# A change to a kernel

A Trainium2 kernel in Tile. Each change is traced through the code before it is run; then its result is given, and at the end why.

## The inputs

From the reference program:

~~~python
D_MODEL = 1024
BATCH = 1
SEQ = 256
DEPTH = 2
RET_HEADS = 4
RET_DK = 128
RET_DV = 256
RET_QK = RET_HEADS * RET_DK
RET_V = RET_HEADS * RET_DV
RET_CHUNK = 128
ROPE_BASE = 10000.0
SB_HEADS = 8
SB_DH = 64
SB_W = SB_HEADS * SB_DH
SB_BLOCK = 128
FF = ((8 * D_MODEL + 3 * 256 - 1) // (3 * 256)) * 256
NORM_EPS = 1e-6
IN_SPLITS = (RET_QK, RET_QK, RET_V, RET_V, SB_W, SB_W, SB_W, D_MODEL, D_MODEL)
IN_COLS = sum(IN_SPLITS)
CHUNK = 64
Q_BLOCK = 128
HEAD_DIM = 64
ROPE_DIM = HEAD_DIM // 4
ROPE_THETA = 500000.0
RMS_EPS = 1e-6
A_HEADS = D_MODEL // (2 * HEAD_DIM)
A_WIDTH = A_HEADS * HEAD_DIM
B_HEADS = D_MODEL // (4 * HEAD_DIM)
B_QK_WIDTH = B_HEADS * 2 * HEAD_DIM
B_VDIM = 2 * HEAD_DIM
B_WIDTH = B_HEADS * B_VDIM
C_WIDTH = D_MODEL // 2
CONV_W = 3
D_HEADS = D_MODEL // (2 * HEAD_DIM)
D_WIDTH = D_HEADS * HEAD_DIM
D_LEFT_CHUNKS = 8
D_BAND = (D_LEFT_CHUNKS + 1) * CHUNK
REL_CLIP = 128
X_HEADS = 4
X_HEAD_DIM = D_MODEL // X_HEADS
N_MEM = 256
D_FF = 2816
def setup_inputs(seed=0):
    out = dict(first_inputs(seed))
    for name, value in second_inputs(seed + 1).items():
        if name != "x":
            out[name + "_2"] = value
    return out
def setup_inputs(seed=0):
    import zlib
    import numpy as np
    out = dict(_drawn_inputs(seed))
    spreads = {}
    factors = {'odd_qk_gains_2': 8.0, 'x_qk_gains_2': 6.222}
    for name, (base, spread) in spreads.items():
        noise = np.random.default_rng([zlib.crc32(name.encode()), seed]).standard_normal(out[name].shape)
        drawn = base * np.exp(spread * noise) if base else spread * noise
        out[name] = jnp.asarray(drawn.astype(out[name].dtype))
    for name, factor in factors.items():
        out[name] = (out[name] * factor).astype(out[name].dtype)
    return out
~~~

## The kernel

This version passes the check below. Parts that the changes do not touch are left out, as marked.

~~~python
import math
from contextlib import ExitStack
import numpy as np
import concourse.bass as bass
import concourse.tile as tile
from concourse import mybir
from concourse._compat import with_exitstack
F32 = mybir.dt.float32
F32R = mybir.dt.float32r
BF16 = mybir.dt.bfloat16
I32 = mybir.dt.int32
AF = mybir.ActivationFunctionType
# ... lines 13 to 15 left out
P = 128
D = 1024
S = 256
NT = S // P
KD = D // P
FF = 2816
KF = FF // P
# ... lines 23 to 37 left out
C_INV, C_COLS = 1280, 1288
# ... lines 39 to 72 left out
class Chunk:
    def __init__(self, w, k0, nk, c0, n, name):
        self.w, self.k0, self.nk, self.c0, self.n, self.name = w, k0, nk, c0, n, name
        self.raw, self.parts, self.left = None, [], 0
    def get(self, k):
        hk = self.nk // 2
        hi, lo = self.parts[k // hk]
        return hi[:, k % hk, :], lo[:, k % hk, :]
class Turned:
    def __init__(self, net, name):
        self.net, self.name, self.tiles = net, name, {}
    def group(self, g, n=4):
        if g not in self.tiles:
            self.tiles[g] = tuple(
                self.net.bp.tile([P, NT, n, P], F32R, tag="b4", name=f"{self.name}{g}{x}") for x in "HL"
            )
        return self.tiles[g]
    def put(self, src, t, g, n=4):
        hi, lo = self.group(g, n)
        self.net.blocks_T(src, f"{self.name}p{t}{g}", hi[:, t], lo[:, t])
    def lhs(self, t):
# ... lines 94 to 96 left out
class Unit:
    def __init__(self, chunk, t, emit):
        self.chunk, self.t, self.emit = chunk, t, emit
        self.before, self.mid, self.after = [], [], []
        chunk.left += 1
class Net:
    RAW, SUBS = 3, 8
    def __init__(self, ctx, tc, a):
# ... lines 105 to 107 left out
        self.wr = pool("wr", self.RAW)
        self.wh = pool("wh", self.SUBS)
        self.wl = pool("wl", self.SUBS)
# ... lines 111 to 113 left out
        self.sp = pool("sp", 6)
        self.acc = pool("acc", 4, space=PSUM)
        self.sd = pool("sd", 4, space=PSUM)
# ... lines 117 to 122 stand in the diff
        self.cst = self.cp.tile([P, C_COLS], F32, tag="cst", name="cst")
        self.ident = self.cst[:, C_ID:C_ID + P]
        self.ntri = self.cst[:, C_NTRI:C_NTRI + P]
        self.nones = self.cst[:, C_NONE:C_NONE + P]
        self.nj = self.cst[:, C_NJ:C_NJ + P]
        self.kmask = self.cst[:, C_KM:C_KM + 2 * P]
        self.cmask = self.cst[:, C_CM:C_CM + 2 * P]
        self.upper = self.cst[:, C_U:C_U + 2 * P]
        self.inv = self.cst[:, C_INV:C_INV + 8]
        self.half = self.cp.tile([P, 16], F32, tag="half", name="half")
        nc.vector.memset(self.half, -0.5)
# ... lines 134 to 142 stand in the diff
        return self.t2.tile(list(shape), dt, tag="t2", name=name)
    def small(self, name, n=16, dt=F32, tag="s16"):
        return self.sp.tile([P, n], dt, tag=tag, name=name)
    def bank(self, name, shape=(P, 512)):
        return self.sd.tile(list(shape), F32, tag="sd", name=name)
    def evac(self, out, in_):
        self.flip = (self.flip + 1) % 3
        if self.flip:
            self.nc.scalar.copy(out=out, in_=in_)
        else:
            self.nc.vector.tensor_copy(out=out, in_=in_)
    def split(self, src, hi, lo):
        nc = self.nc
        self.last_split = nc.scalar.copy(out=hi, in_=src)
        nc.vector.tensor_tensor(out=lo, in0=src, in1=hi.bitcast(F32), op=ALU.subtract)
    def pe_T(self, srcs, out):
        for i, s in enumerate(srcs):
            self.nc.tensor.transpose(out=out[:, i, :], in_=s, identity=self.ident)
    def blocks_T(self, src, name, hi, lo):
        n = hi.shape[1]
        pt = self.bank(name, (P, n, P))
        self.pe_T([src[:, i * P:(i + 1) * P] for i in range(n)], pt)
        self.split(pt, hi, lo)
# ... lines 166 to 172 left out
    def spawn(self, name, gen):
        self.sides.append((name, gen))
# ... lines 175 to 179 left out
                self.sides.remove(item)
    def need(self, *names):
        def run():
# ... lines 183 to 192 stand in the diff
                    out=c.raw,
# ... lines 194 to 216 stand in the diff
            while len(u.chunk.parts) < 2:
                self.prefetch(1)
            u.emit(u)
            for f in u.after:
                f()
# ... lines 222 to 231 stand in the diff
    @staticmethod
    def seq(nch, head, tail):
        head = min(head, nch)
        tail = min(tail, nch - head)
        return (
            [(c, t) for t in range(NT) for c in range(head)]
            + [(c, t) for c in range(head, nch - tail) for t in range(NT)]
            + [(c, t) for t in range(NT) for c in range(nch - tail, nch)]
        )
    def proj(self, lhs, w, K, groups, evac, name, head=0, tail=0):
        nc = self.nc
        chunks = []
        for gi, (c0, n) in enumerate(groups):
            nk = min(2048 // n // 2 * 2, K)
            while K % nk:
                nk -= 2
            chunks += [(gi, Chunk(w, k0, nk, c0, n, f"{name}w{gi}_{k0}")) for k0 in range(0, K, nk)]
        banks = {}
        def emit(u, gi):
            c, t = u.chunk, u.t
            pieces = [(j, min(512, c.n - j)) for j in range(0, c.n, 512)]
            if c.k0 == 0:
                banks[gi, t] = [
                    self.acc.tile([P, 512], F32, tag="acc", name=f"{name}b{gi}_{t}_{j}") for j, _ in pieces
                ]
            lh, ll = lhs(t)
            pbs = banks[gi, t]
            last = c.k0 + c.nk == K
            def mms(k, ps):
                rh, rl = c.get(k)
                kk = c.k0 + k
                for i, (l, r) in enumerate(((lh, rh), (lh, rl), (ll, rh))):
                    for j, m in ps:
                        nc.tensor.matmul(
                            pbs[j // 512][:, :m], l(kk), r[:, j:j + m],
                            start=(kk == 0 and i == 0), stop=(kk == K - 1 and i == 2),
                        )
            if last and len(pieces) > 1:
                steps = [[(k, [p]) for k in range(c.nk)] for p in pieces]
            else:
                ks = [(k, pieces) for k in range(c.nk)]
                steps = [ks[:c.nk // 2], ks[c.nk // 2:]]
            for x in steps[0]:
                mms(*x)
            for f in u.mid:
                f()
            for x in steps[1]:
                mms(*x)
            if last:
                evac(gi, t, banks.pop((gi, t)))
        return [
            Unit(chunks[c][1], t, lambda u, gi=chunks[c][0]: emit(u, gi))
            for c, t in self.seq(len(chunks), head, tail)
        ]
    def projB(self, rhs, w, groups, evac, name):
        nc = self.nc
        units = []
        for gi, c0 in enumerate(groups):
            ch = Chunk(w, 0, KD, c0, 2 * P, f"{name}w{gi}")
            box = {}
            def emit(u, gi=gi, ch=ch, box=box):
                j = u.t
                if j == 0:
                    box["b"] = self.acc.tile([P, 2, S], F32, tag="acc", name=f"{name}b{gi}")
                ob = box["b"][:, j, :]
                rh, rl = rhs()
                for k in range(KD):
                    if k == KD // 2:
                        for f in u.mid:
                            f()
                    wh, wl = ch.get(k)
                    js = slice(j * P, (j + 1) * P)
                    for i, (l, r) in enumerate(((wh, rh), (wh, rl), (wl, rh))):
                        nc.tensor.matmul(
                            ob, l[:, js], r(k), start=(k == 0 and i == 0), stop=(k == KD - 1 and i == 2)
                        )
                if j == 1:
                    evac(gi, box["b"])
            units += [Unit(ch, j, emit) for j in range(2)]
# ... lines 311 to 317 stand in the diff
        ss = self.small(f"{name}ss", 4, tag="nss")
        hn = self.b4(f"{name}n")
        for j in range(2):
            cs = slice(j * 512, (j + 1) * 512)
            yield j
            nc.scalar.activation(
                out=hn[:, cs], in_=src[:, cs], func=AF.Square, scale=1.0 / 32.0, accum_out=ss[:, j:j + 1]
# ... lines 325 to 328 left out
        self.norm_out = (hn, ss[:, 3:4])
    def norm_scale(self, src, hn, rs, gain):
        for j in range(2):
            cs = slice(j * 512, (j + 1) * 512)
# ... lines 333 to 341 stand in the diff
                if scale == 1.0:
                    nc.vector.tensor_tensor(out=hs, in0=pbs[j], in1=hs, op=ALU.add)
                else:
                    nc.vector.scalar_tensor_tensor(
                        out=hs, in0=pbs[j], scalar=scale, in1=hs, op0=ALU.mult, op1=ALU.add
                    )
                if not nxt:
                    nc.sync.dma_start(out=self.out[0, t * P:(t + 1) * P, j * 512:(j + 1) * 512], in_=hs)
# ... lines 350 to 357 stand in the diff
        groups, meta = [], []
        for c in range(0, FF, 512):
            n = min(512, FF - c)
            groups += [(c, n), (FF + c, n)]
            meta += [("g", c, n), ("u", c, n)]
        def evac(gi, t, pbs):
            kind, c, n = meta[gi]
            if kind == "g":
                sg[t] = self.tmp(f"{name}s{c}_{t}")
                nc.scalar.activation(out=sg[t][:, :n], in_=pbs[0][:, :n], func=AF.Silu)
                return
            s = sg.pop(t)
            nc.vector.tensor_tensor(out=s[:, :n], in0=pbs[0][:, :n], in1=s[:, :n], op=ALU.mult)
            def turn():
# ... lines 372 to 380 stand in the diff
        for t in range(NT):
            pt = self.bank(f"{name}p{t}", (P, 4, P))
            self.pe_T([srcs[t][:, i * P:(i + 1) * P] for i in range(4)], pt)
            self.evac(out[:, :, t * P:(t + 1) * P], pt)
# ... lines 385 to 391 left out
    def mixer1(self, l, box, nxt):
        nc, a = self.nc, self.a
        w = a["w_in"][l]
        nm = f"m{l}"
        st = {}
        def tables():
# ... lines 398 to 404 stand in the diff
                st[key] = make()
            return st[key]
        groups = [
# ... lines 408 to 410 left out
        def evac(gi, t, pbs):
            pb = pbs[0]
            if gi < 2:
                sqk = get(("sqk", t), lambda: self.b4(f"{nm}sqk{t}"))
                if gi == 0:
                    nc.scalar.activation(out=sqk[:, 0:512], in_=pb, func=AF.Copy, scale=0.125)
                else:
                    nc.vector.tensor_copy(out=sqk[:, 512:1024], in_=pb)
            elif gi == 2:
                nc.scalar.copy(out=get(("sv", t), lambda: self.tmp(f"{nm}sv{t}")), in_=pb)
                if t == 1:
                    self.spawn("stick", stick())
            elif gi < 5:
                rope(gi - 3, t, pb)
                if gi == 4 and t == 1:
                    self.spawn("ropeT", rope_T())
            elif gi < 7:
                rv = get(("rv", t), lambda: self.b4(f"{nm}rv{t}"))
                nc.scalar.copy(out=rv[:, (gi - 5) * 512:(gi - 4) * 512], in_=pb)
            elif gi < 9:
                rg = get(("rg", t), lambda: self.b4(f"{nm}rg{t}"))
                nc.scalar.activation(out=rg[:, (gi - 7) * 512:(gi - 6) * 512], in_=pb, func=AF.Silu)
                if gi == 8 and t == 1:
                    self.spawn("ret", ret())
            else:
# ... lines 436 to 438 left out
                nc.scalar.activation(out=gt, in_=pb, func=AF.Tanh, scale=0.5)
        def rope(which, t, pb):
            tab = st["tab"][t]
            rqk = get(("rqk", t), lambda: self.b4(f"{nm}rqk{t}"))
            o = rqk[:, which * 512:(which + 1) * 512]
            x = pb.rearrange("p (h two d) -> p h two d", two=2, d=64)
            m = self.tmp(f"{nm}rm{which}_{t}")
            m4 = m.rearrange("p (h two d) -> p h two d", two=2, d=64)
            nc.vector.tensor_tensor(
                out=o.rearrange("p (h c) -> p h c", c=128), in0=pb.rearrange("p (h c) -> p h c", c=128),
                in1=tab[:, 768:896].unsqueeze(1).to_broadcast([P, 4, 128]), op=ALU.mult,
            )
            for i in range(2):
                ss = tab[:, 896 + 64 * i:960 + 64 * i].unsqueeze(1).to_broadcast([P, 4, 64])
                nc.vector.tensor_tensor(out=m4[:, :, i, :], in0=x[:, :, 1 - i, :], in1=ss, op=ALU.mult)
            nc.gpsimd.tensor_tensor(out=o, in0=o, in1=m, op=ALU.add)
        def stick():
# ... lines 456 to 458 left out
            sqT = self.to_T([x[:, 0:512] for x in sqk], nm + "sqT")
            yield
            skT = self.to_T([x[:, 512:1024] for x in sqk], nm + "skT")
            yield
            sb = tuple(self.b4(f"{nm}sb{x}", F32R, (P, 4, S)) for x in "HL")
            st["sb"] = sb
            def scores(pr):
                zs, ab = [], self.b4(f"{nm}az{pr}", F32, (P, 2, 384))
                for i in range(2):
                    b = 64 * i
                    z = self.bank(f"{nm}z{pr}_{i}")
                    nc.tensor.matmul(
                        z[:, 0:256], skT[b:b + 64, pr, 0:128], sqT[b:b + 64, pr, 0:256], start=True, stop=True
                    )
                    nc.tensor.matmul(
                        z[:, 256:384], skT[b:b + 64, pr, 128:256], sqT[b:b + 64, pr, 128:256],
                        start=False, stop=True, skip_group_check=True,
                    )
                    zs.append(z)
                    nc.scalar.activation(out=ab[:, i, :], in_=z[:, 0:384], func=AF.Abs)
                nc.scalar.activation(out=ab, in_=ab, func=AF.Exp, scale=-1.0)
                nc.scalar.activation(out=ab, in_=ab, func=AF.Ln, bias=1.0)
                return zs, ab
            def soft(pr, zs, ab):
                for i in range(2):
                    nc.vector.scalar_tensor_tensor(
                        out=ab[:, i, :], in0=zs[i][:, 0:384], scalar=0.0, in1=ab[:, i, :], op0=ALU.max, op1=ALU.add
                    )
                self.below_diag(ab)
            def suffix(pr, zs, ab):
                ex = self.b4(f"{nm}ex{pr}", F32, (P, 2, 384))
                for i in range(2):
                    z = zs[i]
                    nc.tensor.matmul(z[:, 0:384], self.ntri, ab[:, i, :], start=False, stop=True, skip_group_check=True)
                    nc.tensor.matmul(
                        z[:, 128:256], self.nones, ab[:, i, 256:384], start=False, stop=True, skip_group_check=True
# ... lines 495 to 498 left out
            def pv(pr, ex):
                ob = self.bank(f"{nm}so{pr}", (P, S))
                for i in range(2):
                    b, hh = 64 * i, 2 * pr + i
# ... lines 503 to 507 left out
                self.split(ob, sb[0][:, pr, :], sb[1][:, pr, :])
            ex = None
            for pr in range(4):
                zs, ab = scores(pr)
# ... lines 512 to 526 left out
        def ret():
# ... lines 528 to 540 left out
            for pr in range(2):
# ... lines 542 to 554 left out
                for t in range(NT):
# ... lines 556 to 567 left out
                    for i in range(2):
                        hh = 2 * pr + i
                        nc.vector.bn_stats(out=bn[t][:, hh * 6:hh * 6 + 6], in_=o[:, i, :])
                        nc.vector.bn_aggr(out=mv[t][:, hh * 2:hh * 2 + 2], in_=bn[t][:, hh * 6:hh * 6 + 6])
                    hs = slice(2 * pr, 2 * pr + 2)
# ... lines 573 to 575 left out
                for t in range(NT):
                    yield
                    for i in range(2):
                        hh = 2 * pr + i
# ... lines 580 to 583 left out
                        nc.vector.scalar_tensor_tensor(
                            out=gsl, in0=ob[t][:, i, :], scalar=mv[t][:, 2 * hh:2 * hh + 1], in1=gsl,
                            op0=ALU.subtract, op1=ALU.mult,
                        )
                    todo.append((pr, t))
# ... lines 589 to 595 stand in the diff
            nc.vector.scalar_tensor_tensor(out=o, in0=o, scalar=1.0, in1=pbs[0], op0=ALU.add, op1=ALU.mult)
        so = self.proj(
            lambda t: tuple(lambda k, x=x: st["sb"][x][:, k, t * P:(t + 1) * P] for x in range(2)),
            a["w_sb_o"][l], 4, [(0, 512), (512, 512)], ev_so, nm + "so",
        )
        so[0].before.append(self.need("stick"))
        mT = Turned(self, f"{nm}mT")
        def ev_ro(gi, t, pbs):
# ... lines 604 to 606 left out
            def turn():
                yield
                mT.put(o, t, gi)
            self.spawn(f"merge{gi}{t}", turn())
        ro = self.proj(
            lambda t: st["retT"].lhs(t), a["w_ret_o"][l], KD, [(0, 512), (512, 512)], ev_ro, nm + "ro", tail=2,
        )
        ro[0].before.append(self.need("ret"))
        oo = self.out_proj(mT.lhs, a["w_out"][l], KD, 0.5, nxt, nm + "o")
        oo[4].before.append(self.need("merge10", "merge00"))
        oo[6].before.append(self.need("merge11", "merge01"))
        return units + so + ro + oo
# ... lines 619 to 630 stand in the diff
        nc.vector.tensor_copy(out=self.cols, in_=pt[:, 0:24])
        for c, s in ((0, 0.0625), (1, 0.0625), (4, 0.0625), (5, 0.0625), (8, -0.125), (10, -0.125)):
            nc.vector.tensor_scalar(
                out=self.cols[:, c:c + 1], in0=self.cols[:, c:c + 1], scalar1=s, scalar2=None, op0=ALU.mult
            )
# ... lines 636 to 651 stand in the diff
        nc.vector.tensor_reduce(out=ls[:, 0:2], in_=lj, axis=AX.X, op=ALU.add)
        nc.scalar.activation(out=ls[:, 0:2], in_=ls[:, 0:2], func=AF.Exp)
        nc.vector.tensor_tensor(out=ls[:, 2:3], in0=ls[:, 0:1], in1=ls[:, 1:2], op=ALU.subtract)
        nc.vector.tensor_scalar(
            out=ls[:, 3:4], in0=ls[:, 2:3], scalar1=lam_init, scalar2=-1.0, op0=ALU.add, op1=ALU.mult
        )
        nlam = ls[:, 3:4]
# ... lines 659 to 666 stand in the diff
            nc.vector.tensor_scalar(out=r, in0=self.inv, scalar1=pf, scalar2=None, op0=ALU.mult)
            nc.vector.tensor_scalar(
                out=k, in0=r, scalar1=1.0 / (2.0 * math.pi), scalar2=MAGIC, op0=ALU.mult, op1=ALU.add
            )
            nc.vector.tensor_scalar(out=k, in0=k, scalar1=MAGIC, scalar2=None, op0=ALU.subtract)
# ... lines 672 to 680 left out
            nc.vector.tensor_scalar(
                out=k, in0=k, scalar1=-1.0, scalar2=math.pi / 2.0, op0=ALU.mult, op1=ALU.add
# ... lines 683 to 685 left out
            cs.append(sc)
        self.even_consts = (bq, fb, sl, nlam, cs)
    def head_rms(self, x, nh, dh, name):
        nc = self.nc
        sq = self.b4(f"{name}sq")
# ... lines 691 to 714 left out
    def soft_heads(self, qT, kT, K, mask, qt, g, sums, name):
        nc = self.nc
        nk = qt + 1
# ... lines 718 to 759 left out
    def attend64(self, qT, kT, K, mask, v, put, name):
        nc = self.nc
        box = {}
# ... lines 763 to 767 left out
        def turn(job):
            qt, g = job
            box["pt", job] = self.p_T(box.pop(("p", job)), 4, qt + 1, f"{name}pt{qt}{g}")
# ... lines 771 to 786 left out
        yield from self.pipeline([(qt, g) for qt in range(NT) for g in range(2)], [scores, turn, values])
    def even(self, e, layer, box, extra, nxt):
        nc, a = self.nc, self.a
        w = a["even_w_in_2"][e]
        nm = f"ev{layer}"
# ... lines 792 to 797 left out
        groups = [(1536, 344), (1880, 344), (2224, 344), (2568, 512), (0, 512), (512, 512), (1024, 512)]
        def evac(gi, t, pbs):
# ... lines 800 to 846 left out
        def prep_b(t):
            bq, _, _, _, cs = self.even_consts
# ... lines 849 to 873 left out
        def att_b():
            _, _, sl, nlam, _ = self.even_consts
            while any(n.startswith("bprep") for n, _ in self.sides):
                yield
            qT, kT = ([st.pop((x, t)) for t in range(NT)] for x in ("qB", "kB"))
            bv = [st.pop(("bv", t)) for t in range(NT)]
            box = {}
# ... lines 881 to 904 left out
            def turn(job):
                qt, g = job
                box["pt", job] = self.p_T(box.pop(("p", job)), 2, qt + 1, f"{nm}Bp{qt}{g}")
# ... lines 908 to 922 left out
        def subln(qt, ob):
            sl = self.even_consts[2]
# ... lines 925 to 928 left out
            rs = self.small(f"{nm}brs{qt}")
# ... lines 930 to 937 left out
        def prep_a(t):
# ... lines 939 to 941 left out
            ext = {}
            for n in "qk":
                ext[n] = st[n + "A", t] = self.b4(f"{nm}{n}A{t}", F32, (P, 8, P))
                nc.gpsimd.memset(ext[n][64:66], 1.0)
            cols = slice(t * P, (t + 1) * P)
            nc.gpsimd.dma_start(out=ext["q"][64:65], in_=cum[:, 1, cols])
            nc.gpsimd.dma_start(out=ext["k"][65:66], in_=cum[:, 0, cols])
# ... lines 949 to 952 left out
            self.heads_T(x[:, 0:512], ext["q"], self.cols[0:64, 8:9], f"{nm}qAp{t}")
            yield
            self.heads_T(x[:, 512:1024], ext["k"], self.cols[0:64, 9:10], f"{nm}kAp{t}")
        def att_a():
            while any(n.startswith("aprep") for n, _ in self.sides):
                yield
            qT, kT = ([st.pop((x, t)) for t in range(NT)] for x in ("qA", "kA"))
            av = [st.pop(("av", t)) for t in range(NT)]
            def put(qt, ob, rs):
                o = self.tmp(f"{nm}ao{qt}", (P, 8, 64))
                nc.vector.tensor_tensor(out=o, in0=ob, in1=rs, op=ALU.mult)
                def turn():
                    yield
# ... lines 966 to 972 stand in the diff
    def odd(self, o, layer, box, extra, nxt):
        nc, a = self.nc, self.a
        w = a["odd_w_in_2"][o]
        nm = f"od{layer}"
        st = {}
        cT = Turned(self, f"{nm}cT")
        def get(key, make):
            if key not in st:
                st[key] = make()
# ... lines 982 to 991 stand in the diff
                hk = self.b4(f"{nm}hk{g}", F32, (P, 4, S))
# ... lines 993 to 999 stand in the diff
                yield
                for i in range(0, 4, 2):
                    pb = self.bank(f"{nm}bp{g}{i}", (P, 2, S))
                    for j in range(2):
                        nc.tensor.matmul(pb[:, j, 0:P], hk[:, i + j, P:S], self.nj, start=True, stop=True)
                        nc.tensor.matmul(pb[:, j, P:S], hk[:, i + j, 0:P], self.nj, start=True, stop=True)
                    nc.vector.tensor_tensor(
                        out=b[:, i:i + 2, :], in0=pb, in1=self.kmask.unsqueeze(1).to_broadcast([P, 2, S]), op=ALU.add
                    )
                    yield
        def evac(gi, t, pbs):
            pb = pbs[0]
            if gi < 2:
                x = get(("dqk", t), lambda: self.b4(f"{nm}dqk{t}"))
                self.evac(x[:, gi * 512:(gi + 1) * 512], pb)
                if gi == 1:
                    self.spawn(f"dprep{t}", prep(t))
            else:
                nc.scalar.copy(out=get(("dv", t), lambda: self.tmp(f"{nm}dv{t}")), in_=pb)
                if t == 1:
                    self.spawn("attD", att())
        def prep(t):
            x = st.pop(("dqk", t))
            ss = self.head_rms(x, 16, 64, f"{nm}dn{t}")
# ... lines 1024 to 1033 left out
        def att():
            while any(n.startswith("dprep") or n == "bias" for n, _ in self.sides):
                yield
            qT, kT = ([st.pop((x, t)) for t in range(NT)] for x in "qk")
            dv = [st.pop(("dv", t)) for t in range(NT)]
            bm = st.pop("bm")
            def put(qt, ob, rs):
                ot = self.tmp(f"{nm}do{qt}", (P, 8, 64))
                nc.vector.tensor_tensor(out=ot, in0=ob, in1=rs, op=ALU.mult)
                def turn():
                    yield
                    cT.put(ot.rearrange("p h d -> p (h d)"), qt, 1)
                self.spawn("subln", turn())
            yield from self.attend64(qT, kT, 64, lambda h: bm[h // 4][:, h % 4, :], dv, put, nm + "A")
        def ev_c(gi, pb):
            kind, half = gi % 3, gi // 3
            if kind == 0:
                st["cc", half] = self.tmp(f"{nm}cc{half}", (P, 2, S))
                nc.scalar.copy(out=st["cc", half], in_=pb)
# ... lines 1053 to 1064 left out
            else:
                y = st.pop(("y", half))
                nc.vector.tensor_tensor(out=y, in0=pb, in1=y, op=ALU.mult)
                hi, lo = cT.group(0)
                for i in range(2):
                    b = 2 * half + i
# ... lines 1071 to 1077 stand in the diff
        )
        oo = self.out_proj(cT.lhs, a["odd_w_out_2"][o], KD, 1.0, nxt, nm + "o")
        oo[0].before.append(self.need("attD", "subln"))
        return units + conv + extra + oo
    def x_heads_T(self, src, dst, col, g, name):
        nc = self.nc
        pt = self.bank(f"{name}{g}", (P, 4, P))
        self.pe_T([src[:, (4 * g + i) * P:(4 * g + i + 1) * P] for i in range(4)], pt)
        for j in range(2):
            nc.vector.tensor_scalar(
                out=dst[:, 4 * g + j:4 * g + 4:2, :], in0=pt[:, j::2, :],
                scalar1=self.cols[:, col + j:col + j + 1], scalar2=None, op0=ALU.mult,
            )
    def memory(self, l):
        nc, a = self.nc, self.a
        nm = f"kv{l}"
        kv = {"mT": Turned(self, f"{nm}mT"), "k": {}, "kT": {}, "v": {}, "nv": 0}
        w = a["x_w_kv_2"][l]
        def norm():
# ... lines 1097 to 1103 stand in the diff
                    pass
                hn, rs = self.norm_out
                yield
                self.norm_scale(x, hn, rs, g)
                yield
                for i in range(2):
                    kv["mT"].put(hn[:, i * 512:(i + 1) * 512], t, i)
                    yield
        def prep(t):
            x = kv["k"].pop(t)
            ss = self.head_rms(x, 4, 256, f"{nm}kn{t}")
            yield
            self.head_scale(x, 4, 256, ss)
            yield
            kT = self.b4(f"{nm}kT{t}", F32, (P, KD, P))
            for g in range(2):
                self.x_heads_T(x, kT, 4 * l + 2, g, f"{nm}kp{t}")
            kv["kT"][t] = kT
        def evac(gi, t, pbs):
            which = "k" if gi < 2 else "v"
            if t not in kv[which]:
                kv[which][t] = self.b4(f"{nm}{which}{t}")
            self.evac(kv[which][t][:, (gi % 2) * 512:(gi % 2 + 1) * 512], pbs[0])
            if gi == 1:
                self.spawn(f"kprep{l}", prep(t))
            if gi > 1 and t == 1:
                kv["nv"] = gi - 1
        ks = self.proj(lambda t: kv["mT"].lhs(t), w, KD, [(0, 512), (512, 512)], evac, nm + "k")
        ks[0].before.append(self.need(f"mem{l}"))
        vs = self.proj(
            lambda t: kv["mT"].lhs(t), w, KD, [(1024, 512), (1536, 512)],
            lambda gi, t, pbs: evac(gi + 2, t, pbs), nm + "v",
        )
        kv["norm"] = lambda: self.spawn(f"mem{l}", norm())
        kv["ks"], kv["vs"] = ks, vs
        return kv
    def cross(self, l, box, kv, nxt):
        nc, a = self.nc, self.a
        nm = f"x{l}"
        qq = {}
        oT = Turned(self, f"{nm}oT")
        def attn(t):
# ... lines 1146 to 1152 left out
            kT = kv["kT"]
# ... lines 1154 to 1177 left out
            def turn(g):
                bx["pt", g] = self.p_T(bx.pop(("p", g)), 2, 2, f"{nm}pt{t}{g}")
                nc.vector.reciprocal(out=sums[:, 2 * g:2 * g + 2], in_=sums[:, 2 * g:2 * g + 2])
            def values(g):
# ... lines 1182 to 1192 left out
                nc.vector.tensor_tensor(
                    out=o.rearrange("p (h d) -> p h d", d=S), in0=ob,
                    in1=sums[:, 2 * g:2 * g + 2].unsqueeze(2).to_broadcast([P, 2, S]), op=ALU.mult,
# ... lines 1196 to 1198 left out
            yield from self.pipeline([0, 1], [scores, turn, values, back], lambda i: i < 2 or i - 2 < kv["nv"] or i > 3)
        def evac(gi, t, pbs):
            if t not in qq:
                qq[t] = self.b4(f"{nm}q{t}")
            self.evac(qq[t][:, gi * 512:(gi + 1) * 512], pbs[0])
            if gi == 1:
                self.spawn(f"xat{t}", attn(t))
        q = self.proj(box.lhs, a["x_w_q_2"][l], KD, [(0, 512), (512, 512)], evac, nm + "q", head=4)
        oo = self.out_proj(oT.lhs, a["x_w_o_2"][l], KD, 1.0, nxt, nm + "o", head=4)
        oo[0].before.append(self.need("xat0"))
        oo[4].before.append(self.need("xat1"))
        return q + kv["vs"] + oo
class Phase:
    def __init__(self, net, i, row, first=None):
        self.net, self.i, self.row, self.first = net, i, row, first
        self.box = Turned(net, f"n{i}T")
        self.hn = {}
    def load(self):
        self.g = self.net.gain(self.row, f"g{self.i}")
        if self.first is not None:
            self.gf = self.net.gain(self.first, f"gf{self.i}", pool="b4")
    def scaled(self, t, hn, rs):
# ... lines 1221 to 1230 stand in the diff
        net.norm_scale(h, hn, rs, self.g)
        self.hn[t] = hn
    def turn(self, t):
        hn = self.hn.pop(t)
        for g in range(2):
            self.box.put(hn[:, g * 512:(g + 1) * 512], t, g)
def forward(net, out, stages):
    a = net.a
    net.out = out
    rows = {
        "mix1": lambda l: a["norm_mix"][l],
        "ffn": lambda l: a["norm_ffn"][l],
# ... lines 1243 to 1247 left out
    phases = [
        Phase(net, i, rows[k](l), a["norm_final"] if (k, l) == ("f1", 0) else None)
        for i, (k, l) in enumerate(stages)
    ] + [None]
    second = any(k in ("mix2", "x") for k, _ in stages)
    units, marks = [], []
    kvs = {}
    for i, (k, l) in enumerate(stages):
        ph, nxt = phases[i], phases[i + 1]
        if k == "mix1":
            us = net.mixer1(l, ph.box, nxt)
# ... lines 1259 to 1265 stand in the diff
            kvs[l] = net.memory(l)
            mix = net.even if l % 2 == 0 else net.odd
            us = mix(l // 2, l, ph.box, kvs[l]["ks"], nxt)
            us[6].before.append(kvs[l]["norm"])
        else:
            us = net.cross(l, ph.box, kvs[l], nxt)
        if nxt:
# ... lines 1273 to 1282 stand in the diff
        phases[0].scaled(t, *net.norm_out)
    for t in range(NT):
        phases[0].turn(t)
# ... lines 1286 to 1294 stand in the diff
    ("f1", 0), ("mix2", 0), ("x", 0), ("f2", 0),
    ("f1", 1), ("mix2", 1), ("x", 1), ("f2", 1),
)
_INS = [
    "x", "norm_mix", "w_in", "w_ret_o", "w_sb_o", "w_out", "norm_ffn", "w_gate_up", "w_down", "norm_final",
    "mem_2", "positions_2", "ln_gains_2", "ffn1_w_in_2", "ffn1_w_out_2", "ffn2_w_in_2", "ffn2_w_out_2",
    "even_w_in_2", "even_f_bias_2", "even_qk_gains_2", "even_lambda_2", "even_subln_gain_2", "even_w_out_2",
    "odd_w_in_2", "odd_conv_w_2", "odd_qk_gains_2", "odd_rel_bias_2", "odd_w_out_2",
# ... lines 1303 to 1308 left out
def kernel(**inputs):
    import concourse.bacc as bacc
    from concourse.bass_utils import run_bass_kernel_spmd
    nc = bacc.Bacc("TRN2", target_bir_lowering=False, num_devices=1)
    consts, tables = shape_constants()
    arrays, aps = {}, {}
    for name in _INS + ["consts", "tables"]:
        arr = {"consts": consts, "tables": tables}.get(name)
        if arr is None:
# ... lines 1318 to 1327 left out
~~~

## The check

Each version is built for the chip and then run in the instruction-level simulator with its race detector on. The run must end, and the outputs must be finite and agree with the reference within bounds. A version can fail by a data race, a semaphore race, a deadlock, NaN or inf, wrong values, a read of memory that it has not written, or a refusal by the build. The simulator fills memory that was never written with NaN and refuses most reads of bytes that still belong to an earlier tile. Tile gives a tile its slot at its first write; tiles of one tag take their slots in the order in which the code first writes them, while other ready work may be reordered; a deadlock over slots is found when the kernel is built.

## Change 1, to the kernel above

~~~diff
--- before.py
+++ after.py
@@ -117,6 +117,7 @@
         self.dp = pool("dp", 1, space=bass.MemoryType.DRAM)
         self.flip = 0
         self.sides, self.late = [], []
+        self.split_pending = False
         self.order, self.nd, self.ns, self.done_chunks = [], 0, 0, 0
     def load_consts(self):
         nc, a = self.nc, self.a
@@ -134,9 +135,8 @@
         self.h = [self.cp.tile([P, D], F32, tag=f"h{t}", name=f"h{t}") for t in range(NT)]
         nc.sync.dma_start(out=self.h[0], in_=a["x"][0, 0:P, :])
         nc.scalar.dma_start(out=self.ident, in_=a["consts"][:, C_ID:C_ID + P])
-        nc.sync.dma_start(out=self.h[1], in_=a["x"][0, P:2 * P, :])
     def load_more(self):
-        self.nc.scalar.dma_start(out=self.cst[:, P:], in_=self.a["consts"][:, P:])
+        self.nc.sync.dma_start(out=self.cst[:, P:], in_=self.a["consts"][:, P:])
     def b4(self, name, dt=F32, shape=(P, D)):
         return self.bp.tile(list(shape), dt, tag="b4", name=name)
     def tmp(self, name, shape=(P, 512), dt=F32):
@@ -183,10 +183,10 @@
             while any(n in names for n, _ in self.sides):
                 self.tick()
         return run
-    def prefetch(self, n):
+    def prefetch(self, n, raw=RAW):
         nc = self.nc
         while True:
-            while self.nd < len(self.order) and self.nd - self.ns // 2 < self.RAW:
+            while self.nd < len(self.order) and self.nd - self.ns // 2 < raw:
                 c = self.order[self.nd]
                 c.raw = self.wr.tile([P, c.nk, c.n], F32, tag="wr", name=c.name + "r")
                 nc.sync.dma_start(
@@ -194,23 +194,29 @@
                     in_=c.w[c.k0 * P:(c.k0 + c.nk) * P, c.c0:c.c0 + c.n].rearrange("(k p) n -> p k n", p=P),
                 )
                 self.nd += 1
-            if n <= 0 or self.ns >= 2 * len(self.order) or self.ns - 2 * self.done_chunks >= self.SUBS:
+            if n <= 0 or not self.split_hi():
                 return
-            c = self.order[self.ns // 2]
-            i = self.ns % 2
-            hk = c.nk // 2
-            hi = self.wh.tile([P, hk, c.n], F32R, tag="wh", name=f"{c.name}h{i}")
-            lo = self.wl.tile([P, hk, c.n], F32R, tag="wl", name=f"{c.name}l{i}")
-            r = c.raw[:, i * hk:(i + 1) * hk, :]
-            nc.scalar.copy(out=hi, in_=r)
-            nc.vector.tensor_tensor(out=lo, in0=r, in1=hi.bitcast(F32), op=ALU.subtract)
-            c.parts.append((hi, lo))
-            self.ns += 1
+            self.split_lo()
             n -= 1
+    def split_hi(self):
+        if self.ns >= 2 * len(self.order) or self.ns - 2 * self.done_chunks >= self.SUBS:
+            return False
+        c = self.order[self.ns // 2]
+        i = self.ns % 2
+        hk = c.nk // 2
+        hi = self.wh.tile([P, hk, c.n], F32R, tag="wh", name=f"{c.name}h{i}")
+        self.nc.scalar.copy(out=hi, in_=c.raw[:, i * hk:(i + 1) * hk, :])
+        self.half_split = (c, i, hk, hi)
+        return True
+    def split_lo(self):
+        c, i, hk, hi = self.half_split
+        lo = self.wl.tile([P, hk, c.n], F32R, tag="wl", name=f"{c.name}l{i}")
+        self.nc.vector.tensor_tensor(
+            out=lo, in0=c.raw[:, i * hk:(i + 1) * hk, :], in1=hi.bitcast(F32), op=ALU.subtract
+        )
+        c.parts.append((hi, lo))
+        self.ns += 1
     def run(self, units):
-        for u in units:
-            if u.chunk not in self.order:
-                self.order.append(u.chunk)
         for u in units:
             for f in u.before:
                 f()
@@ -222,10 +228,14 @@
             u.chunk.left -= 1
             while self.done_chunks < len(self.order) and self.order[self.done_chunks].left == 0:
                 self.done_chunks += 1
+            if self.late:
+                self.prefetch(0)
+                self.split_pending and self.split_lo()
+                self.split_pending = False
+                late, self.late = self.late, []
+                for f in late:
+                    f()
             self.prefetch(1)
-            late, self.late = self.late, []
-            for f in late:
-                f()
             self.tick()
             ahead = self.ns - 2 * (self.order.index(u.chunk) + 1)
             self.prefetch(1 if ahead < 4 else 0)
@@ -311,7 +321,7 @@
         return units
     def gain(self, row, name, pool=None):
         g = self.gp.tile([P, D], F32, tag="gain", name=name) if pool is None else self.b4(name)
-        self.nc.scalar.dma_start(out=g, in_=row.partition_broadcast(P))
+        self.nc.sync.dma_start(out=g, in_=row.partition_broadcast(P))
         return g
     def norm_stats(self, src, name):
         nc = self.nc
@@ -333,9 +343,10 @@
             self.nc.vector.scalar_tensor_tensor(
                 out=hn[:, cs], in0=src[:, cs], scalar=rs, in1=gain[:, cs], op0=ALU.mult, op1=ALU.mult
             )
-    def out_proj(self, lhs, w, K, scale, nxt, name, head=0):
+    def out_proj(self, lhs, w, K, scale, nxt, name, head=0, tail=2):
         nc = self.nc
         def evac(gi, t, pbs):
+            self.split_pending = bool(nxt) and self.split_hi()
             gen = self.norm_stats(self.h[t], f"{name}n{t}") if nxt else iter(range(2))
             for j in gen:
                 hs = self.h[t][:, j * 512:(j + 1) * 512]
@@ -350,8 +361,8 @@
             if nxt:
                 hn, rs = self.norm_out
                 self.late.append(lambda: nxt.scaled(t, hn, rs))
-        return self.proj(lhs, w, K, [(0, D)], evac, name, head, tail=2)
-    def ffn(self, box, w_gu, w_dn, scale, nxt, name):
+        return self.proj(lhs, w, K, [(0, D)], evac, name, head, tail=tail)
+    def ffn(self, box, w_gu, w_dn, scale, nxt, name, wide=False):
         nc = self.nc
         act = Turned(self, f"{name}a")
         sg = {}
@@ -372,9 +383,10 @@
                 yield
                 act.put(s, t, c // 512, n // P)
             self.spawn("act", turn())
-        up = self.proj(box.lhs, w_gu, KD, groups, evac, name + "u", head=2)
-        dn = self.out_proj(act.lhs, w_dn, KF, scale, nxt, name + "d")
-        dn[-6].before.append(self.need("act"))
+        up = self.proj(box.lhs, w_gu, KD, groups, evac, name + "u", head=4 if wide else 3)
+        dn = self.out_proj(act.lhs, w_dn, KF, scale, nxt, name + "d",
+                           tail=4 if nxt and nxt.first is not None else 2)
+        dn[-8].before.append(self.need("act"))
         return up + dn
     def to_T(self, srcs, name):
         out = self.b4(name, F32, (P, 4, S))
@@ -398,7 +410,7 @@
             st["tab"] = []
             for t in range(NT):
                 tb = self.b4(f"{nm}tab{t}")
-                nc.scalar.dma_start(out=tb, in_=a["tables"][t])
+                nc.sync.dma_start(out=tb, in_=a["tables"][t])
                 st["tab"].append(tb)
         def get(key, make):
             if key not in st:
@@ -589,7 +601,7 @@
             while todo:
                 yield
                 finish(*todo.pop(0))
-        units = self.proj(box.lhs, w, KD, groups, evac, nm + "p", head=2)
+        units = self.proj(box.lhs, w, KD, groups, evac, nm + "p", head=3)
         units[0].before.append(tables)
         def ev_so(gi, t, pbs):
             o = st["gs", gi, t]
@@ -619,12 +631,14 @@
     def setup2(self):
         nc, a = self.nc, self.a
         rows = self.tmp("rows", (24, P))
-        q = nc.scalar
+        q = nc.sync
         q.dma_start(out=rows[0:8, :], in_=a["x_qk_gains_2"].rearrange("l i (j p) -> (l i j) p", p=P))
         for i in range(2):
             q.dma_start(out=rows[8:10, i * 64:(i + 1) * 64], in_=a["even_qk_gains_2"][0, 0:2, :])
             q.dma_start(out=rows[10:12, i * 64:(i + 1) * 64], in_=a["odd_qk_gains_2"][0])
         q.dma_start(out=rows[12:24, :], in_=a["odd_conv_w_2"][0].rearrange("w (b p) -> (w b) p", p=P))
+        for _ in range(4):
+            yield
         pt = self.bank("rowsT")
         nc.tensor.transpose(out=pt[:, 0:24], in_=rows, identity=self.ident[0:24, 0:24])
         self.cols = self.cp.tile([P, 24], F32, tag="cols", name="cols")
@@ -636,16 +650,18 @@
     def setup_even(self, e, lam_init):
         nc, a = self.nc, self.a
         bq = self.cp.tile([P, 2, 64], F32, tag="bqg", name="bqg")
-        nc.scalar.dma_start(out=bq, in_=a["even_qk_gains_2"][e, 2:4, :].partition_broadcast(P))
+        nc.sync.dma_start(out=bq, in_=a["even_qk_gains_2"][e, 2:4, :].partition_broadcast(P))
         fb = self.cp.tile([P, 8], F32, tag="fb", name="fb")
-        nc.scalar.dma_start(out=fb, in_=a["even_f_bias_2"][e].partition_broadcast(P))
+        nc.sync.dma_start(out=fb, in_=a["even_f_bias_2"][e].partition_broadcast(P))
         sl = self.cp.tile([P, P], F32, tag="sl", name="sl")
-        nc.scalar.dma_start(out=sl, in_=a["even_subln_gain_2"][e].partition_broadcast(P))
+        nc.sync.dma_start(out=sl, in_=a["even_subln_gain_2"][e].partition_broadcast(P))
         nc.vector.tensor_scalar(out=sl, in0=sl, scalar1=1.0 - lam_init, scalar2=None, op0=ALU.mult)
         lp = self.tmp("lp", (P, 2, 2, 64))
-        nc.scalar.dma_start(
+        nc.sync.dma_start(
             out=lp, in_=a["even_lambda_2"][e].rearrange("(a b) d -> a b d", b=2).partition_broadcast(P)
         )
+        yield
+        yield
         lj = self.tmp("lj", (P, 2, 64))
         nc.vector.tensor_tensor(out=lj, in0=lp[:, :, 0, :], in1=lp[:, :, 1, :], op=ALU.mult)
         ls = self.cp.tile([P, 4], F32, tag="ls", name="ls")
@@ -659,8 +675,11 @@
         cs = []
         for t in range(NT):
             pi = self.cp.tile([P, 1], I32, tag=f"pi{t}", name=f"pi{t}")
-            nc.scalar.dma_start(out=pi, in_=a["positions_2"][0, t * P:(t + 1) * P].unsqueeze(1))
+            nc.sync.dma_start(out=pi, in_=a["positions_2"][0, t * P:(t + 1) * P].unsqueeze(1))
             pf = self.cp.tile([P, 1], F32, tag=f"pf{t}", name=f"pf{t}")
+            yield
+            yield
+            yield
             nc.vector.tensor_copy(out=pf, in_=pi)
             r = self.cp.tile([P, 8], F32, tag=f"rr{t}", name=f"rr{t}")
             k = self.cp.tile([P, 8], F32, tag=f"rk{t}", name=f"rk{t}")
@@ -966,7 +985,7 @@
                     cT.put(o.rearrange("p h d -> p (h d)"), qt, 0)
                 self.spawn("subln", turn())
             yield from self.attend64(qT, kT, 66, lambda h: self.cmask, av, put, nm + "A")
-        units = self.proj(box.lhs, w, KD, groups, evac, nm + "p", head=2)
+        units = self.proj(box.lhs, w, KD, groups, evac, nm + "p", head=3)
         oo = self.out_proj(cT.lhs, a["even_w_out_2"][e], KD, 1.0, nxt, nm + "o")
         oo[0].before.append(self.need("attA", "attB", "subln"))
         return units + extra + oo
@@ -982,10 +1001,10 @@
             return st[key]
         def bias():
             ext = self.tmp("ext", (8, 384))
-            nc.scalar.dma_start(out=ext[:, 0:257], in_=a["odd_rel_bias_2"][o])
+            nc.sync.dma_start(out=ext[:, 0:257], in_=a["odd_rel_bias_2"][o])
             nc.vector.tensor_copy(out=ext[:, 257:384], in_=ext[:, 256:257].to_broadcast([8, 127]))
             dr = self.dp.tile([8, 384], F32, tag="ext", name="extd")
-            nc.scalar.dma_start(out=dr, in_=ext)
+            nc.sync.dma_start(out=dr, in_=ext)
             yield
             st["bm"] = []
             for g in range(2):
@@ -993,7 +1012,7 @@
                 src = bass.AP(
                     tensor=dr.tensor, offset=dr.offset + g * 4 * 384 + 1, ap=[[1, P], [384, 4], [1, S]]
                 )
-                nc.scalar.dma_start(out=hk, in_=src)
+                nc.sync.dma_start(out=hk, in_=src)
                 b = self.b4(f"{nm}bm{g}", F32, (P, 4, S))
                 st["bm"].append(b)
                 yield
@@ -1071,7 +1090,7 @@
                     self.split(
                         y[:, i, :].rearrange("p (t c) -> p t c", c=P), hi[:, :, b, :], lo[:, :, b, :]
                     )
-        units = self.proj(box.lhs, w, KD, [(1536, 512), (2048, 512), (2560, 512)], evac, nm + "p", head=2)
+        units = self.proj(box.lhs, w, KD, [(1536, 512), (2048, 512), (2560, 512)], evac, nm + "p", head=3)
         units[0].before.append(lambda: self.spawn("bias", bias()))
         conv = self.projB(
             box.rhs, w, [c + 256 * half for half in range(2) for c in (512, 1024, 0)], ev_c, nm + "c"
@@ -1097,7 +1116,7 @@
             g = self.gain(a["ln_gains_2"][l, 3], f"{nm}g", pool="b4")
             for t in range(NT):
                 x = self.b4(f"{nm}m{t}")
-                nc.scalar.dma_start(out=x, in_=a["mem_2"][0, t * P:(t + 1) * P, :])
+                nc.sync.dma_start(out=x, in_=a["mem_2"][0, t * P:(t + 1) * P, :])
                 yield
                 yield
                 for _ in self.norm_stats(x, f"{nm}n{t}"):
@@ -1221,10 +1240,7 @@
         net = self.net
         h = net.h[t]
         if self.first is not None:
-            net.norm_scale(h, hn, rs, self.gf)
-            for j in range(2):
-                cs = slice(j * 512, (j + 1) * 512)
-                net.nc.vector.tensor_copy(out=h[:, cs], in_=hn[:, cs])
+            net.norm_scale(h, h, rs, self.gf)
             for _ in net.norm_stats(h, f"n{self.i}f{t}"):
                 pass
             hn, rs = net.norm_out
@@ -1259,7 +1275,7 @@
         elif k == "ffn":
             us = net.ffn(ph.box, a["w_gate_up"][l], a["w_down"][l], 1.0, nxt, f"f{l}")
         elif k == "f1":
-            us = net.ffn(ph.box, a["ffn1_w_in_2"][l], a["ffn1_w_out_2"][l], 0.5, nxt, f"p{l}")
+            us = net.ffn(ph.box, a["ffn1_w_in_2"][l], a["ffn1_w_out_2"][l], 0.5, nxt, f"p{l}", wide=l == 0)
         elif k == "f2":
             us = net.ffn(ph.box, a["ffn2_w_in_2"][l], a["ffn2_w_out_2"][l], 0.5, nxt, f"q{l}")
         elif k == "mix2":
@@ -1273,10 +1289,16 @@
             us[0].before.append(nxt.load)
             us[-1].mid.append(lambda nxt=nxt: nxt.turn(0))
         if i:
-            us[1].mid.append(lambda ph=ph: ph.turn(1))
+            heads = [j for j, u in enumerate(us[:5]) if u.t == 0 and all(v.t == 0 for v in us[:j])]
+            us[heads[-1]].mid.append(lambda ph=ph: ph.turn(1))
         units += us
+    for u in units:
+        if u.chunk not in net.order:
+            net.order.append(u.chunk)
     net.load_consts()
     phases[0].load()
+    net.prefetch(0, 1)
+    net.nc.sync.dma_start(out=net.h[1], in_=a["x"][0, P:2 * P, :])
     for t in range(NT):
         for _ in net.norm_stats(net.h[t], f"first{t}"):
             pass
@@ -1286,9 +1308,10 @@
     def setup():
         net.load_more()
         if second:
-            net.setup2()
-            net.setup_even(0, 0.8 - 0.6 * math.exp(0.0))
-    units[1].before.append(setup)
+            yield from net.setup2()
+            yield from net.setup_even(0, 0.8 - 0.6 * math.exp(0.0))
+    at = 150 if len(units) > 300 else 1
+    units[at].before.append(lambda: net.spawn("setup", setup()))
     net.run(units)
 STAGES = (
     ("mix1", 0), ("ffn", 0), ("mix1", 1), ("ffn", 1),
~~~

### Trace

1. The hunks in order.
- `Net.__init__`: adds the Python flag `split_pending`.
- `load_consts`/`load_more`: the load of `h[1]` moves out; the load of `cst[:, P:]` goes from `nc.scalar` to `nc.sync`.
- `prefetch`: gains `raw=RAW`; its split is cut into `split_hi` (tag `wh`, ScalarE) and `split_lo` (tag `wl`, VectorE).
- `run`: order building moves to `forward`; the late functions run before `prefetch(1)`.
- `gain`, `tables`, `setup2`, `setup_even`, `bias`, `norm`: queue changes, with some added `yield`.
- `out_proj`/`ffn`: `split_hi` in evac, a `tail` argument, `head` 3 or 4, `dn[-8]`.
- mixers: `head=3` (tag `acc`, 4 PSUM banks).
- `scaled`: `norm_scale(h, h, ...)` in place.
- `forward`: turn(1) is placed by `heads`; `net.prefetch(0, 1)`; the `h[1]` load; setup becomes a generator spawned at `units[150]` when there are over 300 units.

2. Does the default `raw=RAW` resolve? `RAW, SUBS = 3, 8` stands in the class body above the method, so the name exists when the default is evaluated. `net.prefetch(0, 1)` loads one raw chunk, because `nd - 0 < 1` holds once, then returns at `n <= 0`. `net.order` is filled just before. This closes.

3. Can the pending half split be lost or doubled? In evac, `self.split_pending = bool(nxt) and self.split_hi()`, and the same evac ends with `self.late.append(...)` when `nxt` holds. `run` then takes `if self.late:`, calls `prefetch(0)`, which returns before any split, and then `split_lo()`. With `nxt` None the flag is False. `split_lo` uses the stored `(c, i, hk, hi)` and raises `ns` by one. No other split comes between. For the raw chunk, the previous `prefetch` filled `nd` to `ns//2 + 3` where chunks remain. A call at even `ns` has at least the next chunk, and `ns >= 2 * len(self.order)` stops it at the end. The slot gate `ns - 2*done_chunks >= 8` is tested in `split_hi`. This closes.

4. Do `acc` banks run out with `head=3`? Projection chunks are 512 wide with nk = 4, two per group. `seq` gives t0: c0, c1, c2; t1: c0, c1, c2; then c3 for both t. Open banks at most are (0,t), (1,0), (1,1), so 3 of 4. With `wide`, head 4 covers groups 0 and 1 whole: t0 closes each group in turn. For `tail=4` in the down projection, 22 k-tiles at nk = 2 make 11 chunks; the single group holds two banks per t, four in all, already held from chunk 0. Both close.

5. Where is `need("act")` for `dn[-8]`? The list has 22 entries, so it is entry 14. With tail 4 that is c7 at t = 0, k-tiles 14 and 15. Entries before it read k up to 13, groups 0 to 3 of the activation. The last groups 4 and 5 are read from k = 16 on, after the wait. The turns of groups 0 to 3 were spawned many units earlier, although the tick body is left out. No fault shows.

6. Is the in-place `norm_scale(h, h, rs, gf)` sound? Each half reads `src[:, cs]` and writes the same slice with the same access pattern, and the statistics were taken before. Tile orders the following `norm_stats`. The old copy gave `h` the same values. This closes.

7. `h[1]`: the load is issued after `prefetch(0, 1)` and before the `norm_stats(net.h[t])` loop. Its writer comes before its reader, so this closes.

8. Who writes the constants, and when? `load_consts` allocates `cst` as `[P, C_COLS]`. Its only DMA into it is `out=self.ident, in_=a["consts"][:, C_ID:C_ID + P]`. Everything else comes from `out=self.cst[:, P:]` in `load_more`. The widths agree: ident 128, ntri 128, nones 128, nj 128, kmask 256, cmask 256, upper 256 sum to 1280, which is `C_INV`. So `ntri` and `nones` are in the part that only `load_more` writes. The printed caller of `load_more` is `setup`.

9. Counting units to place 150. mixer1: IN_COLS is 6656, so 13 groups of 512 with 2 chunks each give 52 units. `so` has K = 4, one chunk per group, 4 units. `ro` has 4 chunks, 8 units. `oo` has nk = 2 and 4 chunks, 8 units. Total 72. ffn: ten groups of 512 at 2 chunks and two of 256 with nk = 8 at 1 chunk make 22 chunks, 44 units; down adds 22, total 66. The first four stages hold 2 × 138 = 276 units. The stage list goes on with f1 (66 more), so the length passes 300 and `at = 150`. Unit 150 is unit 12 of the second layer's mixer1 (138 to 209).

10. What reads the constants before unit 150? In mixer1 of layer 0, `evac` at `gi == 2`, `t == 1` runs `self.spawn("stick", stick())`. Group 2 is chunks 4 and 5, so this falls at about unit 11. `suffix` then issues `nc.tensor.matmul(z[:, 0:384], self.ntri, ab[:, i, :], ...)` and one with `self.nones`. `so[0].before.append(self.need("stick"))` forces stick to finish before unit 52. Every layer-0 suffix matmul is therefore traced before unit 52, while `load_more` is traced after unit 150 starts.

11. Could Tile reorder the load to the front? The load is a later write to bytes that earlier instructions read, so Tile makes it wait for those reads (write after read). It cannot supply them. Before the change, `units[1].before.append(setup)` issued it ahead of stick. The left-out lines of `stick` do not show another load, and the old version needed none.

12. What do the early matmuls read? `cst` has its slot through the ident DMA, but columns 128 onward have no writer yet. The bytes were never written and hold the simulator's NaN fill. They are used as the stationary operand. The root event is the read of unwritten columns.

13. Other places: the queue changes keep Tile's tracked dependencies. The `yield`s in `setup_even` sit before uses in the second network, from unit 276 on, some 126 units after the spawn, so `cols` and `even_consts` have ample ticks. Neither is met earlier than step 12.

14. Weighing: the split halves, banks and in-place norm close. The constant load at unit 150 against its layer-0 reads before unit 52 is certain on every schedule. The forecast is a failure by reading never-written columns of `cst`; a NaN report is the alternative face of the same fault.

Verdict before the run: it reads memory that it has not written, or goes out of bounds (chance of passing: 3 in 100).

### Result

The version read memory that it had not written, or went out of bounds.

~~~text
RuntimeError: Attempt to read data for sbuf tensor cst_89 (id: 6) accessed memory that's uninitialized
~~~

## Trying a fix

Steps 8 to 12 found this: the message's `cst_89` is the tile `cst`, read past column 128 before `load_more` writes it. The repair has to trace `load_more` before the first `stick`; `units[1]` does that and leaves the rest of `setup` at unit 150.

~~~diff
--- before.py
+++ after.py
@@ -1307,8 +1307,8 @@
         phases[0].turn(t)
     def setup():
-        net.load_more()
         if second:
             yield from net.setup2()
             yield from net.setup_even(0, 0.8 - 0.6 * math.exp(0.0))
+    units[1].before.append(net.load_more)
     at = 150 if len(units) > 300 else 1
     units[at].before.append(lambda: net.spawn("setup", setup()))
~~~

The load of `cst[:, P:]` is traced before unit 1, so `ntri`, `nones` and the masks have a writer before `stick` starts at about unit 11. It needs no new slot. `rows` and `lp` hold `t2` slots across the added `yield`s while layer 1 uses the same tag, and the size of that pool is not printed. A pass is still the likelier result. Chance of passing: 85 in 100.

The patched version passed the check.

The run confirms that `load_more` ahead of `stick` closes the failure, and that the feared shortage of `t2` slots does not occur; the patched version was not run on a chip. The patch cures the fault. It gives up only the delay of the constants load: `setup2` and `setup_even` still start at unit 150. The other hunks passed only together, so none is proven alone.

## Why change 1 failed

The rule comes from the check: most reads, these matmuls' included, need an earlier write to the same bytes. Tile orders conflicting accesses by the order in which the code emits them, so it can only place a late load behind the reads. Before the change, `units[1].before.append(setup)` emitted the load ahead of them.

On a chip, by the code, layer 0 would multiply by whatever bytes lay in `cst`, because the constants arrive later (not run).

The trace in hindsight. The forecast was right. Steps 8 to 10 decided it, and their counts hold: 72 + 66 = 138 units a layer, 276 for four stages, 342 with `f1`, spawn at unit 11, `so[0]` at unit 52.

Step 4 is false in "so 3 of 4": `banks.pop` closes group 0 for t = 1 before group 1 opens for t = 1, so at most 2 are open. Its "Projection chunks are 512 wide" is also false for `even`, whose first three groups are 344 wide, though they too have nk = 4 and two chunks each. Nor does it hold for the last two groups of `ffn`'s up projection, 256 wide with nk = 8 and one chunk each, and its "two per group" is false for `so`, whose K = 4 gives one chunk per group.

The unit 276 of step 13 is where the second network starts, not where the first use falls: `f1` reads neither `cols` nor `even_consts`. Their printed readers come no earlier than `mix2`, which starts at unit 342, 192 units after the spawn.

Step 8 takes the column layout partly from left-out constants. The failing run settles the `cst` read. The patched version keeps the split halves, banks and in-place norm unchanged and passes, so they do no harm together under this check.

To carry over. When a change delays a setup routine, list every tile that it fills and count the units to the first reader of each, helpers spawned by earlier stages included, not only the readers that the setup was named for.
